# A change to a kernel

A Trainium2 kernel in raw Bass. Each change is traced through the code before it is run; then its result is given, and at the end why.

## The inputs

From the reference program:

~~~python
D_MODEL = 2048
BATCH = 1
SEQ = 256
DEPTH = 1
GMLP_WIDTH = 1024
GMLP_GROUPS = 8
GMLP_GROUP_DIM = GMLP_WIDTH // GMLP_GROUPS
CHUNK = 128
ATTN_HEADS = 8
HEAD_DIM = 128
ATTN_WIDTH = ATTN_HEADS * HEAD_DIM
Q_LORA_RANK = 512
IDX_HEADS = 16
IDX_HEAD_DIM = 64
IDX_ROPE_DIM = 32
INDEX_TOPK = 256
QUERY_BLOCK = 128
ROPE_THETA = 10000.0
FFN_HIDDEN = -(-8 * D_MODEL // (3 * 256)) * 256
N_MOD = 6
NORM_EPS = 1e-6
COL_UV = 0
COL_QLAT = COL_UV + 2 * GMLP_WIDTH
COL_K = COL_QLAT + Q_LORA_RANK
COL_V = COL_K + ATTN_WIDTH
COL_KIDX = COL_V + ATTN_WIDTH
COL_IDXW = COL_KIDX + IDX_HEAD_DIM
COL_GATE = COL_IDXW + IDX_HEADS
IN_COLS = COL_GATE + 2 * D_MODEL
DEPTH_2 = 2
N_A_LAYERS = DEPTH_2 // 2
N_B_LAYERS = DEPTH_2 - N_A_LAYERS
RMS_EPS = 1e-6
E_A = D_MODEL
POOL_WINDOWS = (2, 4, 8, 16)
N_POOL_GROUPS = len(POOL_WINDOWS)
POOL_GROUP_DIM = E_A // N_POOL_GROUPS
HEADS_PER_GROUP = D_MODEL // HEAD_DIM
DILATED_PAIRS = ((128, 1), (512, 4), (2048, 16))
NEG_INF = -1e30
def setup_inputs(seed=0):
    out = dict(first_inputs(seed))
    for name, value in second_inputs(seed + 1).items():
        if name != "x":
            out[name + "_2"] = value
    return out
def setup_inputs(seed=0):
    import zlib
    import numpy as np
    out = dict(_drawn_inputs(seed))
    spreads = {}
    factors = {'gmlp_ln_b': 8.0, 'kidx_ln_b': 5.438, 'norm_kv_2': 3.58, 'norm_b_2': 3.432}
    for name, (base, spread) in spreads.items():
        noise = np.random.default_rng([zlib.crc32(name.encode()), seed]).standard_normal(out[name].shape)
        drawn = base * np.exp(spread * noise) if base else spread * noise
        out[name] = __import__('jax').numpy.asarray(drawn.astype(out[name].dtype))
    for name, factor in factors.items():
        out[name] = (out[name] * factor).astype(out[name].dtype)
    return out
~~~

## The kernel

This version passes the check below. Parts that the changes do not touch are left out, as marked.

~~~python
from contextlib import ExitStack, contextmanager
import numpy as np
import concourse.bass as bass
from concourse import mybir
F32 = mybir.dt.float32
F32R = mybir.dt.float32r
BF16 = mybir.dt.bfloat16
ALU = mybir.AluOpType
ACT = mybir.ActivationFunctionType
AX_X = mybir.AxisListType.X
P = 128
TT = 2
T = TT * P
D = 2048
KD = D // P
N = 512
UNIT = 1024
RING = 4
# ... lines 19 to 36 left out
for _name, _cols in (("c", KD), ("b_mod", 96), ("g_pre_mix", KD), ("g_post_mix", KD), ("qlat_g", 4),
# ... lines 38 to 41 left out
GATE_M, SCALE_F, SHIFT_F, GATE_F = (4 * (START_BLOCKS + 4 * i) for i in range(4))
A_UNITS = 4 * 19 + 8 + 8 * 8 + 4 * 8 + 4 * 8 + FT * 16 + 4 * (FK // 2) + 4 * 20 + 3 * 32
Q_HEADS = 4
Q_TILES = HEADS2 // Q_HEADS * NG
B_UNITS = Q_TILES * 8
# ... lines 47 to 52 stand in the diff
(LATENT3, KIDX3, K3, V3, K3B, V3B, QI3, UV3, QI3B, UV3B, Q3, UU3, Q3B, UU3B, GATES0) = (
    PHASE3 + i for i in (0, 2, 3, 5, 7, 9, 11, 13, 15, 17, 19, 21, 23, 25, 27))
MERGE0, OUT0, FFN0 = GATES0 + 64, GATES0 + 96, GATES0 + 128
# ... lines 56 to 66 left out
START_LEAD = 2
START_AT = {}
for _q in range(QUARTERS - 1):
    for _kt in range(KD):
        _unit = START_LEAD + _kt * (KD - START_LEAD) // KD if _q == 0 else _kt
# ... lines 72 to 81 left out
NARROW = [q * PHASE + PHASE - 1 for q in range(QUARTERS - 1)] + [KIDX3]
TILES_BEFORE_GATES = (QUARTERS - 1) * PARTS + 12
# ... lines 84 to 103 left out
    def at(self, name, div=1):
        n = self.n.get(name, 0) // div
        step = self.steps.get(name, 0)
        if self.turn is None or not step:
            return n
        assert step % div == 0
        return self.turn * (step // div) + n
    def up(self, name, k=1, div=1):
        self.n[name] = self.n.get(name, 0) + k
        return self.at(name, div)
# ... lines 114 to 128 left out
def two_blocks(nc, x_in, fm_in, row_in, table_in, mask1_in, mask2_in, pool_in, ws_in, kidx_in,
               wa, wb, wc, out):
    with ExitStack() as ctx:
        def sem(name):
            return ctx.enter_context(nc.semaphore(name))
# ... lines 134 to 140 left out
        raw = sb("raw", [P, RING, UNIT])
        hi = sb("hi", [P, RING, UNIT], F32R)
        lo = sb("lo", [P, RING, UNIT], F32R)
# ... lines 144 to 151 left out
        modfm = sb("modfm", [P, 96])
        fA = sb("fA", [P, KD])
# ... lines 154 to 158 left out
        ones = sb("ones", [P, 1])
# ... lines 160 to 173 left out
        Hh = sb("Hh", [P, KD, T], F32R)
        Hl = sb("Hl", [P, KD, T], F32R)
        free = top[0]
        KB = 1024
# ... lines 178 to 192 left out
        xnT = sb("xnT", [P, KD, T], at=sg_at + 16 * KB)
# ... lines 194 to 213 left out
        macc = sb("macc", [P, 2, UNIT])
# ... lines 215 to 250 left out
        acc = ctx.enter_context(nc.psum_tensor("acc", [P, 4, N], F32))
        tb = ctx.enter_context(nc.psum_tensor("tb", [P, 4, N], F32))
# ... lines 253 to 256 left out
        x_tile = [sem(f"x_tile{tt}") for tt in range(TT)]
# ... lines 258 to 266 left out
        unit_split = sem("unit_split")
        hi_ready = sem("hi_ready")
# ... lines 269 to 278 left out
        in_hi = sem("in_hi")
        in_scaled = sem("in_scaled")
# ... lines 281 to 285 left out
        mod_read = sem("mod_read")
        mod_taken = sem("mod_taken")
# ... lines 288 to 312 left out
        fa_ready = sem("fa_ready")
# ... lines 314 to 322 left out
        def cols(start, n):
            return bass.ds(start, n) if not isinstance(start, int) else slice(start, start + n)
        def vec(name, k, n=1):
            return fm[:, cols(k + FM[name], n)]
        def late_sums(block):
            if block >= LATE_WIDE - 2:
                return (macc_end, macc_tok)[block % 2][:]
            return macc[:, block % 2, :]
# ... lines 331 to 338 left out
        def _(sp):
            sp.dma_start(fm[:], fm_in).then_inc(fm_loaded, 16)
            c = Counts()
            def load(src):
                s = c.slot("unit", RING)
                if c.n.get("unit", 0) >= RING:
                    sp.wait_ge(unit_split, c.at("unit") - (RING - 1))
                sp.dma_start(raw[:, s, 0:src.shape[-1]], src).then_inc(raw_loaded[s], 16)
                c.up("unit")
            def load_start(m):
                if m >= START_SLOTS:
                    sp.wait_ge(mod_used, m - START_SLOTS + 1)
                sp.dma_start(start_raw[m % START_SLOTS][:], wa[m]).then_inc(start_loaded[m % START_SLOTS], 16)
            def load_late(i):
                if i == 0:
                    sp.wait_ge(unit_used, RING + Q3B + 2)
                if i == 2:
                    sp.wait_ge(gmlp_ready, 4)
                if i >= LATE_SLOTS:
                    sp.wait_ge(mod_used, START_UNITS + i - LATE_SLOTS + 1)
                sp.dma_start(late_raw[i % LATE_SLOTS][:], wa[START_UNITS + i]).then_inc(late_loaded[i % LATE_SLOTS], 16)
            def stream(w, first, units):
                turns = (units - first) // RING
                with c.loop(sp, turns, unit=RING) as turn:
                    for j in range(RING):
# ... lines 364 to 372 stand in the diff
                    load_start(q * KD + kt)
                if unit in LATE:
                    load_late(LATE.index(unit))
# ... lines 376 to 379 left out
            for tt in range(TT):
                for i, q in enumerate((3, 2)):
                    sp.wait_ge(out_ready, 2 * tt + i + 1)
                    sp.dma_start(out[tt * P:(tt + 1) * P, q * N:(q + 1) * N], x[:, tt, q * N:(q + 1) * N]).then_inc(stored, 16)
            sp.wait_ge(stored, 3 * TT * 16)
# ... lines 385 to 390 stand in the diff
                               pattern=[[0, 8], [1, P]], channel_multiplier=-1).then_inc(ws_ready, 1)
            pool.wait_ge(rstd_ready, 3)
            for tt in range(TT):
                ins = pool.tensor_scalar(kn[:, tt, :], kx[:, tt, 0:IDIM], mv[:, tt, 0:1], rstd[:, tt:tt + 1],
                                         ALU.subtract, ALU.mult)
# ... lines 396 to 400 left out
            pool.tensor_tensor(kn[:], kn[:], both(1), ALU.add).then_inc(kn_step, 1)
# ... lines 402 to 409 left out
            pool.tensor_tensor(kd[:, :, 0:IROPE], kd[:, :, 0:IROPE], kr[:], ALU.add).then_inc(kn_step, 1)
# ... lines 411 to 414 left out
        def _(act):
            c = Counts()
            def split(units, n_wide=UNIT):
                for _ in range(units):
                    n = 4 * 80 if c.n.get("unit", 0) in NARROW else n_wide
                    c.up("raw", MODS.get(c.n.get("unit", 0), 0))
                    r, s = c.slot("raw", RING), c.slot("unit", RING)
                    act.wait_ge(raw_loaded[r], c.at("raw", RING) * 16 + 16)
                    c.up("raw")
                    act.wait_ge(unit_used, c.at("unit") + 1)
                    act.activation(hi[:, s, 0:n], raw[:, r, 0:n], ACT.Copy).then_inc(hi_ready, 1)
                    c.up("unit")
            def split_to(unit, n=UNIT):
                split(unit - c.n.get("unit", 0), n)
# ... lines 429 to 433 left out
            def take_hi(dst, k, b, gain=None, last=True):
                if gain is None:
                    ins = act.activation(dst[:, cols(k, 2), :], tb[:, b, :].rearrange("p (k t) -> p k t", k=2), ACT.Copy)
                else:
                    for j in range(2):
                        ins = act.activation(dst[:, cols(k + j, 1), :], tb[:, b:b + 1, j * T:(j + 1) * T], ACT.Copy,
                                             scale=gain(j))
# ... lines 441 to 446 left out
            def copy_tile(dst, k):
                for b in range(2):
                    act.wait_ge(tr_copy, c.up("copy"))
                    act.activation(dst[:, cols(k + 2 * b, 2), :], tb[:, b, :].rearrange("p (k t) -> p k t", k=2),
                                   ACT.Copy).then_inc(tb_free[b], 1)
            def read_out(dst_of, pair, func=ACT.Copy, scaled=False):
                for tt in range(TT):
                    ins = act.activation(dst_of(tt), acc[:, 2 * pair + tt, :], func,
                                         scale=rstd[:, tt:tt + 1] if scaled else 1.0)
                    ins.then_inc(acc_free[2 * pair + tt], 1)
            def square_tile(pair, col):
                tile_done(3)
                for tt in range(TT):
                    act.activation(junk[:, tt, :], acc[:, 2 * pair + tt, :], ACT.Square,
                                   accum_out=ssqp[:, tt, cols(col, 1)]).then_inc(evac, 1)
            def half_root(tt, base):
                act.wait_ge(half_squared, c.at("squared"))
                act.wait_ge(base_ready, base)
                act.activation(std[:, tt:tt + 1], ssqp[:, tt, 3:4], ACT.Sqrt, scale=1.0 / D, bias=var[:, tt:tt + 1])\
                    .then_inc(half_std, 1)
            def load_root():
                act.activation(best8[:, 0, 0:1], ones[:], ACT.Sqrt)
            def chunk(i):
                return slice(i * N, (i + 1) * N)
            def spread_rows(dst, rows):
                for q in rows:
                    b = 2 + q % 2
                    act.wait_ge(row_ready, c.up("row"))
                    act.activation(dst[:, q * N:(q + 1) * N], tb[:, b, :], ACT.Copy).then_inc(tb_free[b], 1)
# ... lines 476 to 483 left out
                act.wait_ge(unit_used, RING + unit + 1)
            def put_by(part):
                finished(2 + 2 * part + 1)
# ... lines 487 to 504 stand in the diff
            for tt in range(TT):
                act.wait_ge(x_tile[tt], 16)
                ins = act.activation(xn[:, tt, :], x[:, tt, :], ACT.Square, accum_out=ssq[:, tt:tt + 1])
# ... lines 508 to 510 left out
            for tt in range(TT):
                act.activation(xn[:, tt, :], x[:, tt, :], ACT.Copy, scale=rstd[:, tt:tt + 1]).then_inc(xn_ready, 1)
            for k in range(KD // 2):
                act.wait_ge(tr_copy, c.up("copy"))
                act.activation(xnT[:, 2 * k:2 * k + 2, :], tb[:, k % 3, :].rearrange("p (k t) -> p k t", k=2), ACT.Copy)\
# ... lines 516 to 523 stand in the diff
                at += n
            act.dma_start(mask1[:], mask1_in).then_inc(const_in, 16)
            for part in range(PARTS):
                split_to(2 * part + 7)
                if part == PARTS - 2:
                    scale_in(1)
                put_by(part)
            split_to(2 * PHASE - 1)
            scale_in(2)
            split_to(3 * PHASE - 1)
            scale_in(3)
            split_to(KIDX3)
            act.wait_ge(in_split, QUARTERS + 1)
# ... lines 537 to 548 left out
            act.activation(kxT[0:80, :], tb[0:80, 2, 0:T], ACT.Copy).then_inc(tb_free[2], 1)
            split_to(K3B)
            act.wait_ge(tr_copy, c.up("copy"))
            act.activation(kx[:], tb[:, 2, 0:TT * 80].rearrange("p (t n) -> p t n", t=TT), ACT.Copy).then_inc(tb_free[2], 1)
            split_to(K3B + 1)
            take_hi_tile(qlath, 0, lambda j: vec("qlat_g", j))
# ... lines 555 to 569 left out
            act.activation(kT2[0:64, 0, :], tb[0:64, 2, 0:T], ACT.Copy)
            act.activation(kT2[64:128, 1, :], tb[64:128, 2, 0:T], ACT.Copy).then_inc(tb_free[2], 1)
# ... lines 572 to 593 left out
            for upto in range(GATES0 + 10, MERGE0 + 6):
# ... lines 595 to 598 left out
                if since_exp == 0 and 0 <= exp_of < HEADS1:
                    for tt, at in ((0, slice(T, T + P)), (1, slice(0, T))):
                        act.wait_ge(att_ready, c.up("att"))
                        ins = act.activation(att1[:, at], att1[:, at], ACT.Exp, bias=nmax[:, tt:tt + 1],
                                             accum_out=esum[:, tt:tt + 1])
                    ins.then_inc(exp_ready, 1)
                if since_turn == 0 and 0 <= turn_of < HEADS1:
                    act.wait_ge(tr_copy, c.up("copy"))
                    act.activation(pt1[:], tb[:, 1, 0:384], ACT.Copy).then_inc(tb_free[1], 1)
# ... lines 608 to 619 left out
            for q in range(4):
                split_to(OUT0 + 7 + q)
                act.wait_ge(row_ready, c.up("row"))
                act.activation(gm1[:, q * N:(q + 1) * N], tb[:, 2, :], ACT.Copy).then_inc(tb_free[2], 1)
            for t in range(3):
# ... lines 625 to 628 left out
                if t == 1:
                    split_to(OUT0 + 25)
                    act.wait_ge(mod_used, START_UNITS + RING_LATE)
                    act.dma_start(x[:], x_in).then_inc(x_loaded, 16)
            split_to(FFN0)
            base = c.up("base", 3) - 3
            def square_out(tt):
                act.activation(junk[:, tt, :], acc[:, 2 + tt, :], ACT.Square, accum_out=ssqp[:, tt, 3:4]).then_inc(half_squared, 1)
# ... lines 637 to 655 left out
            def scaled_hi(kt, b, at):
                return act.activation(Hh[:, kt, :], tb[:, b, at:at + T], ACT.Identity, scale=fA[:, kt:kt + 1],
                                      bias=modfm[:, SHIFT_F + kt:SHIFT_F + kt + 1])
# ... lines 659 to 706 left out
            for tt in range(TT):
# ... lines 708 to 711 left out
                act.activation(junk[:, tt, :], acc[:, 2 + tt, :], ACT.Square, accum_out=ssqp[:, tt, 3:4]).then_inc(half_squared, 1)
# ... lines 713 to 726 left out
            for kt in range(2):
                act.wait_ge(tr_split, c.up("split"))
                act.activation(Hh[:, kt, :], tb[:, kt, 0:T], ACT.Copy, scale=vec("norm_a", kt)).then_inc(first_normed, 1)
# ... lines 730 to 786 left out
            def take_queries(n):
                b, g = divmod(n, NG)
                split_to(QUERIES_AT[n] + 5)
                for bank in range(2):
                    act.wait_ge(tr_copy, c.up("copy"))
                    k = 2 * bank * NG + g
                    act.activation(qT2[b % 2][:, k:k + NG + 1:NG, :], tb[:, bank, :].rearrange("p (k t) -> p k t", k=2), ACT.Copy)\
                        .then_inc(tb_free[bank], 1)
# ... lines 795 to 801 left out
            def take_keys(head):
                split_to(SCORES_AT[head] + 3 + 4)
                act.wait_ge(tr_copy, c.up("copy"))
                act.activation(pt2[:], tb[:, 3, 0:384], ACT.Copy).then_inc(tb_free[3], 1)
# ... lines 806 to 853 left out
            for i in range(3):
                split(8)
                n = c.up(f"acc{i % 2}")
# ... lines 857 to 865 left out
            for tt in range(TT):
# ... lines 867 to 871 left out
                for q in range(2):
                    act.activation(x[:, tt, q * N:(q + 1) * N], xg[:, tt, q * N:(q + 1) * N], ACT.Copy, scale=rstd[:, tt:tt + 1])\
# ... lines 874 to 877 left out
        def _(dve):
# ... lines 879 to 882 left out
            def split(units, n_wide=UNIT):
                for _ in range(units):
# ... lines 885 to 887 left out
                    for q, kt in START_AT.get(c.n.get("unit", 0), ()):
                        start_unit(q, kt)
                    if c.n.get("unit", 0) in LATE:
                        late_unit(LATE.index(c.n["unit"]))
                    r, s = c.slot("raw", RING), c.slot("unit", RING)
                    dve.wait_ge(hi_ready, c.up("unit"))
                    dve.tensor_tensor(lo[:, s, 0:n], raw[:, r, 0:n], hi[:, s, 0:n].bitcast(F32), ALU.subtract)\
                        .then_inc(unit_split, 1)
                    c.up("raw")
            def split_to(unit, n=UNIT):
                split(unit - c.n.get("unit", 0), n)
            def tile_done(ahead=RING):
                dve.wait_ge(unit_used, c.at("unit") + (RING - ahead))
            def late_unit(i):
                block, kt = i // KD, i % KD
                dst = late_sums(block)
# ... lines 904 to 910 stand in the diff
                    else:
                        dve.wait_ge(unit_split, c.n["late"])
                if block < LATE_WIDE - 2:
# ... lines 914 to 916 left out
                else:
                    s = c.slot("raw", RING)
                    dve.wait_ge(raw_loaded[s], c.at("raw", RING) * 16 + 16)
                    w = raw[:, s, :]
                if kt == 0:
                    ins = dve.tensor_scalar(dst, w, vec("c", kt), None, ALU.mult)
                else:
                    ins = dve.scalar_tensor_tensor(dst, w, vec("c", kt), dst, ALU.mult, ALU.add)
                if block < LATE_WIDE - 2:
                    ins.then_inc(mod_used, 1)
                else:
# ... lines 928 to 939 stand in the diff
            def inverse_root():
                dve.wait_ge(std_ready, c.up("std"))
                dve.reciprocal(rstd[:], std[:]).then_inc(rstd_ready, 1)
                dve.wait_ge(rstd_ready, c.n["std"])
            def rms(n):
                dve.tensor_scalar(var[:], ssq[:], 1.0 / n, EPS, ALU.mult, ALU.add).then_inc(var_ready, 1)
# ... lines 946 to 950 left out
            def base_of(tt):
                chain(dve.tensor_reduce(ssq[:, tt], ssqp[:, tt, 0:3], AX_X, ALU.add))
                dve.tensor_scalar(var[:, tt], ssq[:, tt], 1.0 / D, EPS, ALU.mult, ALU.add).then_inc(base_ready, 1)
            def chunk(i):
                return slice(i * N, (i + 1) * N)
            def sum_squares(parts=4):
                chain(dve.tensor_reduce(ssq[:], ssqp[:, :, 0:parts], AX_X, ALU.add))
            def layer_norm_stats(src, chunks):
# ... lines 959 to 965 left out
                dve.tensor_scalar(var[:], mv[:, :, 1:2].rearrange("p t a -> p (t a)"), EPS, None, ALU.add)\
                    .then_inc(var_ready, 1)
                inverse_root()
            def rotate(pair, dst, heads, dim, half, cos, sin, width=N, src=None):
# ... lines 970 to 972 left out
                for tt in range(TT):
                    at, tmp, o = h4(src(tt) if src else acc[:, 2 * pair + tt, 0:width]), h4(sgt[:, tt, 0:width]), h4(dst(tt))
# ... lines 975 to 981 left out
                    if src is None:
                        ins.then_inc(acc_free[2 * pair + tt], 1)
                for tt in range(TT):
                    tmp, o = h4(sgt[:, tt, 0:width]), h4(dst(tt))
                    ins = dve.tensor_tensor(o[:, :, 0:rot], o[:, :, 0:rot], tmp[:, :, 0:rot], ALU.add)
# ... lines 987 to 989 left out
            def take_lo(dst, src_hi, k, b, gain=None, last=True):
                if gain is None:
                    ins = dve.tensor_tensor(dst[:, cols(k, 2), :], tb[:, b, :].rearrange("p (k t) -> p k t", k=2),
                                            src_hi[:, cols(k, 2), :].bitcast(F32), ALU.subtract)
                else:
                    for j in range(2):
                        ins = dve.scalar_tensor_tensor(dst[:, cols(k + j, 1), :], tb[:, b:b + 1, j * T:(j + 1) * T], gain(j),
                                                       src_hi[:, cols(k + j, 1), :].bitcast(F32), ALU.mult, ALU.subtract)
                if last:
                    ins.then_inc(tb_free[b], 1)
            def take_lo_tile(dst, src_hi, k, gain=None, banks=(0, 1)):
                for i, b in enumerate(banks):
                    dve.wait_ge(tr_hi, c.up("hi"))
                    take_lo(dst, src_hi, k + 2 * i, b, gain and (lambda j, i=i: gain(2 * i + j)))
            def masked_scores(att, parts, tokens):
                for dst, scores, mask, free in parts:
                    ins = dve.scalar_tensor_tensor(dst, scores, SCALE, mask, ALU.mult, ALU.add)
# ... lines 1007 to 1011 left out
                    ins = dve.tensor_reduce(nmax[:, tt:tt + 1], att[:, at], AX_X, ALU.max, negate=True)
                    ins.then_inc(att_ready, 1)
                    dve.wait_ge(att_ready, c.up("att"))
# ... lines 1015 to 1021 stand in the diff
                s = m % START_SLOTS
                dve.wait_ge(start_loaded[s], 16 * (m // START_SLOTS + 1))
                if kt == 0:
                    ins = dve.tensor_scalar(dst, start_raw[s][:], vec("c", kt), None, ALU.mult)
                else:
                    ins = dve.scalar_tensor_tensor(dst, start_raw[s][:], vec("c", kt), dst, ALU.mult, ALU.add)
# ... lines 1028 to 1039 stand in the diff
                    ins = dve.tensor_scalar(h_now[:, j, :], xnT[:, j, :], fA[:, j:j + 1], modfm[:, 4 + j:5 + j], ALU.mult, ALU.add)
                chain(ins)
                dve.wait_ge(in_hi, i + 1)
                dve.tensor_tensor(Hl[:, k:k + 2, :], h_now[:, k:k + 2, :], Hh[:, k:k + 2, :].bitcast(F32), ALU.subtract)\
                    .then_inc(in_split, 1)
            def start_lo(q):
                dve.wait_ge(in_hi, q + 2)
                dve.tensor_tensor(Hl[:, 4 * q:4 * q + 4, :], xnT[:, 4 * q:4 * q + 4, :], Hh[:, 4 * q:4 * q + 4, :].bitcast(F32), ALU.subtract)\
                    .then_inc(in_split, 1)
# ... lines 1049 to 1063 stand in the diff
                dve.wait_ge(unit_used, RING + last + 1)
                for tt in range(TT):
                    dve.wait_ge(acc_free[2 * (part % 2) + tt], part // 2 + 2)
                    dve.tensor_tensor(part_at(part, tt), acc[:, 2 * pair + tt, :], part_at(part, tt), ALU.add)                        .then_inc(acc_free[2 * pair + tt], 1)
# ... lines 1068 to 1071 left out
            for q in range(1, QUARTERS - 1):
# ... lines 1073 to 1089 left out
            add_part(QUARTERS - 1, 0, 0, K3 + 1)
            for tt in range(TT):
                dve.wait_ge(acc_free[tt], (QUARTERS - 1) * PARTS // 2 + 2)
            rotate(None, lambda tt: tok[:, 1, tt, :], 4, HD, HD // 2, ropeC, ropeS, src=lambda tt: part_at(0, tt))
            split_to(V3B)
            take_lo_tile(qlatl, qlath, 0, lambda j: vec("qlat_g", j))
            split_to(V3B + 1)
            add_part(QUARTERS - 1, 2, 1, V3 + 1)
# ... lines 1098 to 1101 left out
            add_part(QUARTERS - 1, 1, 0, K3B + 1)
            split_to(QI3 + 2)
            add_part(QUARTERS - 1, 3, 1, V3B + 1)
            split_to(UV3 + 1)
            for tt in range(TT):
                dve.wait_ge(acc_free[tt], (QUARTERS - 1) * PARTS // 2 + 3)
# ... lines 1108 to 1118 left out
            def add_uv(part):
                last = UV3 + 4 * (part - 4) + 1
                add_part(QUARTERS - 1, part, 1, last)
# ... lines 1122 to 1129 left out
            for i in range(IH):
# ... lines 1131 to 1141 left out
                else:
                    ins = dve.scalar_tensor_tensor(score[:, keys[tt]], rl[:, tt, 0:w], weight(0), score[:, keys[tt]],
                                                   ALU.mult, ALU.add)
                chain(ins)
                dve.scalar_tensor_tensor(score[:, keys[tt]], rl[:, tt, w:2 * w], weight(1), score[:, keys[tt]],
                                         ALU.mult, ALU.add).then_inc(relu_read, 1)
# ... lines 1148 to 1152 left out
            for tt in range(TT):
                ins = dve.scalar_tensor_tensor(z[:, tt, 0:GW], z[:, tt, 0:GW], mv[:, tt, 0:1], ln_g[:], ALU.subtract, ALU.mult)
# ... lines 1155 to 1212 left out
            for k in range(6):
                split_to(TURN0 + k + 5)
                dve.wait_ge(tr_hi, c.up("hi"))
# ... lines 1216 to 1234 left out
            for k in range(2):
                split_to(MERGE0 + k + 5)
                dve.wait_ge(tr_hi, c.up("hi"))
# ... lines 1238 to 1243 left out
            def gated_tile(dst, gains, pair, col):
                for tt in range(TT):
                    dve.wait_ge(evac, c.up("evac"))
                    dve.tensor_tensor(dst[:, tt, cols(col, N)], acc[:, 2 * pair + tt, :], gains[:, cols(col, N)], ALU.mult)\
                        .then_inc(acc_free[2 * pair + tt], 1)
# ... lines 1249 to 1264 left out
            def add_out(tt):
                dve.wait_ge(half_squared, c.up("squared"))
                dve.tensor_tensor(mix[:, tt, 3 * N:], acc[:, 2 + tt, :], gm1[:, 3 * N:], ALU.mult).then_inc(acc_free[2 + tt], 1)
                half_inverse(rstd, tt)
                dve.wait_ge(acc_free[2 + tt], TILES_BEFORE_OUT // 2 + 3)
                for i in range(4):
                    dve.scalar_tensor_tensor(x[:, tt, chunk(i)], mix[:, tt, chunk(i)], rstd[:, tt:tt + 1], x[:, tt, chunk(i)],
                                             ALU.mult, ALU.add).then_inc(x2_ready, 1)
# ... lines 1273 to 1297 left out
            dve.wait_ge(tr_hi, c.up("hi"))
# ... lines 1299 to 1301 left out
            for k in range(1, KD // 2):
                dve.wait_ge(tr_hi, c.up("hi"))
# ... lines 1304 to 1308 left out
            def hidden(n, units=16):
                split(units - 2)
                tile_done(2)
                for tt in range(TT):
                    dve.tensor_tensor(tok[:, 0, tt, :], acc[:, 2 + tt, :], sgt[:, tt, :], ALU.mult).then_inc(acc_free[2 + tt], 1)
# ... lines 1314 to 1328 left out
            def add_chunk(tt, i):
                dve.scalar_tensor_tensor(x[:, tt, chunk(i)], fmix[:, tt, chunk(i)], rstd[:, tt:tt + 1], x[:, tt, chunk(i)],
                                         ALU.mult, ALU.add).then_inc(x3_ready, 1)
            def take_pair(k):
                dve.wait_ge(tr_hi, c.up("hi"))
                take_lo(Hl, Hh, 2 * k, (k + 1) % 4, lambda j: vec("norm_a", 2 * k + j))
            for tt in range(TT):
# ... lines 1336 to 1338 left out
                dve.tensor_tensor(fmix[:, tt, 3 * N:], acc[:, 2 + tt, :], gm2[:, 3 * N:], ALU.mult).then_inc(acc_free[2 + tt], 1)
# ... lines 1340 to 1344 left out
            for kt in range(2):
                dve.wait_ge(first_normed, kt + 1)
                dve.scalar_tensor_tensor(Hl[:, kt, :], tb[:, kt, 0:T], vec("norm_a", kt), Hh[:, kt, :].bitcast(F32),
                                         ALU.mult, ALU.subtract).then_inc(tb_free[kt], 1)
# ... lines 1349 to 1374 left out
            with c.loop(dve, 2, unit=16, raw=16, hi=4) as i:
                for e in range(2):
# ... lines 1377 to 1382 left out
                    for b in range(2):
                        k = t * 4 + 2 * b
                        dve.wait_ge(tr_hi, c.up("hi"))
# ... lines 1386 to 1497 left out
            for tt in range(TT):
# ... lines 1499 to 1502 left out
                dve.tensor_tensor(x[:, tt, n], acc[:, 2 + tt, :], x[:, tt, n], ALU.add).then_inc(acc_free[2 + tt], 1)
# ... lines 1504 to 1509 left out
        def _(pe):
            c = Counts()
            pe.sem_inc(unit_used, RING)
            pe.sem_inc(mod_read, 2)
# ... lines 1514 to 1516 left out
            def products(dst, h, l, k, s, kts, n, first, last):
                for i in range(kts):
                    for tt in range(TT):
                        a, b = h[:, k + i, tt * P:(tt + 1) * P], l[:, k + i, tt * P:(tt + 1) * P]
                        w = slice(i * n, (i + 1) * n)
                        pe.matmul(dst(tt), a, hi[:, s, w], start=first and i == 0, stop=False)
                        pe.matmul(dst(tt), a, lo[:, s, w], start=False, stop=False)
                        mm = pe.matmul(dst(tt), b, hi[:, s, w], start=False, stop=last and i == kts - 1)
                mm.then_inc(unit_used, 1)
            def open_tile(pair, n=N):
                for tt in range(TT):
                    pe.wait_ge(acc_free[2 * pair + tt], c.at(f"acc{pair}") + 1)
                c.up(f"acc{pair}")
                return lambda tt: acc[:, 2 * pair + tt, 0:n]
            def unit(dst, h, l, k, kts, n, first, last):
                s, u = c.slot("unit", RING), c.n.get("unit", 0)
                c.up("raw", 1 + MODS.get(u, 0))
                c.up("unit")
                pe.wait_ge(unit_split, c.at("raw"))
# ... lines 1536 to 1538 left out
            def tile(h, l, pair, units, n=N, kts=2, k=0, dst=None, before={}, after={}):
                if dst is None:
                    dst = open_tile(pair, n)
# ... lines 1542 to 1547 left out
            def tile_by_halves(h, l, pair, units):
                dst = open_tile(pair)
# ... lines 1550 to 1552 left out
                for i in range(units - RING, units):
                    held.append((i, c.slot("unit", RING), c.up("raw")))
                    c.up("unit")
                for tt in range(TT):
                    for i, s, split in held:
                        if tt == 0:
                            pe.wait_ge(unit_split, split)
                        for j in range(2):
                            a, b = h[:, 2 * i + j, tt * P:(tt + 1) * P], l[:, 2 * i + j, tt * P:(tt + 1) * P]
                            w = slice(j * N, (j + 1) * N)
                            pe.matmul(dst(tt), a, hi[:, s, w], start=False, stop=False)
                            pe.matmul(dst(tt), a, lo[:, s, w], start=False, stop=False)
                            mm = pe.matmul(dst(tt), b, hi[:, s, w], start=False, stop=i == units - 1 and j == 1)
# ... lines 1566 to 1569 left out
            def keep_warm(bank, n, h, l):
                for _ in range(n):
                    pe.matmul(acc[:, bank, :], h[:, 0, 0:P], l[:, 0:2, :].rearrange("p k t -> p (k t)"), start=True, stop=True)
            def read_out(pair):
                for tt in range(TT):
                    pe.wait_ge(acc_free[2 * pair + tt], c.at(f"acc{pair}") + 1)
# ... lines 1576 to 1595 left out
            def late_sum(block):
                if block == 0:
                    pe.wait_ge(relu_ready, IH)
                if block // 2 < LATE_WIDE - 2:
# ... lines 1600 to 1606 stand in the diff
                ins.then_inc(mod_read, 1)
                c.up("late")
            def spread(src, rows):
# ... lines 1610 to 1613 left out
                        ins = pe.transpose(tb[:, b, j * P:(j + 1) * P], src(4 * q + j).to_broadcast([P, P]), ident[:])
                    ins.then_inc(row_ready, 1)
            pe.wait_ge(ident_loaded, 16)
# ... lines 1617 to 1625 stand in the diff
                transpose_pair(lambda tt, j: xn[:, tt, (2 * k + j) * P:(2 * k + j + 1) * P], k % 3, tr_copy)
            def latent(q):
                for i in range(2):
                    if q == 0:
                        pe.wait_ge(in_split, i + 1)
                    unit(lambda tt: tb[:, tt, :], Hh, Hl, 4 * q + 2 * i, 2, N, q == i == 0, q == QUARTERS - 1 and i == 1)
            def index_unit(q):
                s, u = c.slot("unit", RING), c.n.get("unit", 0)
                c.up("raw", 1 + MODS.get(u, 0))
                c.up("unit")
                pe.wait_ge(unit_split, c.at("raw"))
                for i in range(4):
                    w, k = slice(i * 80, (i + 1) * 80), 4 * q + i
                    last = q == QUARTERS - 1 and i == 3
                    pe.matmul(tb[0:80, 2, 0:T], hi[:, s, w], Hh[:, k, :], start=q == i == 0, stop=False)
                    pe.matmul(tb[0:80, 2, 0:T], lo[:, s, w], Hh[:, k, :], start=False, stop=False)
                    mm = pe.matmul(tb[0:80, 2, 0:T], hi[:, s, w], Hl[:, k, :], start=False, stop=last)
                mm.then_inc(unit_used, 1)
            def part_tile(q, pair, before={}, after={}):
                dst = open_tile(pair)
# ... lines 1646 to 1661 left out
            for q in range(QUARTERS - 1):
# ... lines 1663 to 1692 left out
            q3 = QUARTERS - 1
            pe.wait_ge(in_split, QUARTERS + 1)
# ... lines 1695 to 1738 left out
            def output(head):
                taken(1)
                fill(2)
                vh = lambda tt: v[:, tt, cols(head * HD, HD)]
# ... lines 1743 to 1789 left out
            for t in range(3):
                tile(mergedh, mergedl, t % 2, 8, before={6: split_now} if t == 0 else {}, after=hooks if t == 0 else {})
            assert LATE_SUMS[2 * (LATE_WIDE - 2) - 1] < FFN0 - RING
# ... lines 1793 to 1799 stand in the diff
                    pe.wait_ge(xn_ready, TT + (3 if k < 2 else 4))
                else:
                    pe.wait_ge(xs_ready, 1 if k < 6 else 2)
# ... lines 1803 to 1826 left out
            with c.loop(pe, FT - FFN_MOD, unit=16, raw=16, acc0=1, acc1=1, tb0=1, tb1=1):
# ... lines 1828 to 1833 left out
            for t in range(4):
                if t == 0:
                    tile(hidh, hidl, 0, FK // 2, before={FK // 2 - 2: split_now}, after={1: last_hidden, 3: lambda: spread(lambda j: fG[:, j:j + 1], (2, 3))})
                elif t < 3:
# ... lines 1838 to 1844 stand in the diff
            def turn_x3(k):
                pe.wait_ge(x3_ready, 4 + k // 2 + 1)
                b = (k + 1) % 4
# ... lines 1848 to 1858 left out
            def pooling_group(g, before={}, after={}):
                def pooled():
                    pe.wait_ge(pool_loaded, 16)
                    read_out(0)
                    for b in range(2):
                        fill(2 + b)
                        for j in range(2):
                            us = lambda s: u[:, s, (2 * b + j) * P:(2 * b + j + 1) * P]
                            m = lambda at, n: poolM[:, cols(g, 1), at:at + n].rearrange("p a t -> p (a t)")
# ... lines 1868 to 1882 left out
            with c.loop(pe, 3, unit=20, raw=20, acc0=1, acc1=1, tb0=1, tb1=1, tb2=2, tb3=2) as g:
                pooling_group(g + 1, after={1: last_group})
            with c.loop(pe, 2, unit=16, raw=16, acc0=1, acc1=1, tb0=2, tb1=2):
# ... lines 1886 to 1896 left out
            with c.loop(pe, 3, unit=16, raw=16, acc0=1, acc1=1, tb0=1, tb1=1, tok=1):
# ... lines 1898 to 1972 left out
def _layout(a):
    w_mod, b_mod = a["w_mod"][0], a["b_mod"][0]
# ... lines 1975 to 1978 left out
    late = [m * D + b * UNIT for m in (gate_m, scale_f, shift_f, gate_f) for b in range(2)]
    wmod += [w_mod[:, at:at + UNIT].reshape(KD, P, UNIT) for at in late]
    b_mod = np.concatenate([b_mod[at:at + N] for at in blocks] + [b_mod[at:at + UNIT] for at in late])
# ... lines 1982 to 2017 left out
    stream, at, first = [wmod[0:RING_MODS], wa[0:min(MODS)]], RING_MODS, min(MODS)
    for unit in sorted(MODS):
        stream += [wa[first:unit], wmod[at:at + 1]]
        at, first = at + 1, unit
# ... lines 2022 to 2042 left out
~~~

## The check

Each version is built for the chip and then run in the instruction-level simulator with its race detector on. The run must end, and the outputs must be finite and agree with the reference within bounds. A version can fail by a data race, a semaphore race, a deadlock, NaN or inf, wrong values, a read of memory that it has not written, or a refusal by the build. The simulator fills memory that was never written with NaN and refuses most reads of bytes that still belong to an earlier tile. The race detector takes semaphore waits and drains, with what follows from them, as order. Queue order serves between TensorE's matmuls and transposes, except in the row-tile case below; on another engine it does not order a compute instruction's write after an earlier compute instruction's read, whatever the distance. It also counts as data races, when nothing orders them, two engines on one PSUM bank and 32-partition quadrant, reads included; two matmuls from different row tiles of one tiling mode into one bank and quadrant; and two Pool instructions in which different Q7 cores both read or both write the same 16 partitions, the cores being counted from each operand's start partition. A wait on an engine's compute instruction covers its earlier compute instructions. Most reads of SBUF or PSUM bytes last written under another tensor's name are refused, padding included.

## Change 1, to the kernel above

~~~diff
--- before.py
+++ after.py
@@ -47,6 +47,7 @@
 C_UNITS = 64
 QUARTERS = 4
 START_UNITS = QUARTERS * KD
+SUMS = QUARTERS + 1
 PHASE = 19
 PARTS = 8
 PHASE3 = (QUARTERS - 1) * PHASE
@@ -364,9 +365,10 @@
                         load(w[bass.ds(turn * RING + (first + j), 1)].rearrange("a p n -> (a p) n"))
                 for i in range(first + turns * RING, units):
                     load(w[i])
-            for tt in range(TT):
-                sp.dma_start(x[:, tt, :], x_in[:, tt, :]).then_inc(x_tile[tt], 16)
             for m in range(KD):
+                if m in (2, 4):
+                    tt = m // 2 - 1
+                    sp.dma_start(x[:, tt, :], x_in[:, tt, :]).then_inc(x_tile[tt], 16)
                 load_start(m)
             for unit in range(FFN0):
                 for q, kt in START_AT.get(unit, ()):
@@ -385,6 +387,8 @@
         @block.gpsimd
         def _(pool):
             pool.memset(ones[:], 1.0).then_inc(memory_set, 1)
+            pool.wait_ge(hi_ready, 1)
+            pool.tensor_tensor(lo[:, 0, :], raw[:, 0, :], hi[:, 0, :].bitcast(F32), ALU.subtract).then_inc(unit_split, 1)
             pool.wait_ge(row_loaded, 4 * 16)
             pool.memset(kT2[:], 0.0).then_inc(memory_set, 1)
             pool.affine_select(out=wsT[:], in_=wsT[:], compare_op=ALU.is_ge, fill=0.0, base=0,
@@ -487,18 +491,21 @@
                 for tt in range(TT):
                     b = 2 * (part % 2) + tt
                     act.activation(part_at(part, tt), acc[:, b, :], ACT.Copy).then_inc(acc_free[b], 1)
+            def scaled_in(k, dst):
+                shift = 8 * (k // 4) + 4 + k % 4
+                return act.activation(dst[:, k, :], xnT[:, k, :], ACT.Identity, scale=fA[:, k:k + 1], bias=modfm[:, shift:shift + 1])
+            def scale_pair(i):
+                act.wait_ge(fa_ready, i + 1)
+                for k in (2 * i, 2 * i + 1):
+                    ins = scaled_in(k, Hh)
+                ins.then_inc(in_hi, 1)
             def scale_in(q):
-                act.wait_ge(fa_ready, q + 1)
+                act.wait_ge(fa_ready, q + 2)
                 for k in range(4 * q, 4 * q + 4):
-                    shift = 8 * q + 4 + k % 4
-                    ins = act.activation(Hh[:, k, :] if q == 0 else xnT[:, k, :], xnT[:, k, :], ACT.Identity,
-                                         scale=fA[:, k:k + 1], bias=modfm[:, shift:shift + 1])
-                    if q == 0 and k % 2 == 1:
-                        ins.then_inc(in_hi, 1)
-                if q > 0:
-                    ins.then_inc(in_scaled, 1)
-                    act.wait_ge(in_scaled, q)
-                    act.activation(Hh[:, 4 * q:4 * q + 4, :], xnT[:, 4 * q:4 * q + 4, :], ACT.Copy).then_inc(in_hi, 1)
+                    ins = scaled_in(k, xnT)
+                ins.then_inc(in_scaled, 1)
+                act.wait_ge(in_scaled, q)
+                act.activation(Hh[:, 4 * q:4 * q + 4, :], xnT[:, 4 * q:4 * q + 4, :], ACT.Copy).then_inc(in_hi, 1)
             act.dma_start(ident[:], table_in[:, 0:P]).then_inc(ident_loaded, 16)
             act.wait_ge(memory_set, 1)
             load_root()
@@ -516,8 +523,10 @@
                     .then_inc(tb_free[k % 3], 1)
             for b in range(3):
                 act.wait_ge(tb_free[b], 1 + len(range(b, KD // 2, 3)))
-            split_to(START_LEAD)
-            scale_in(0)
+            split_to(1)
+            scale_pair(0)
+            split_to(2)
+            scale_pair(1)
             at = P
             for dst, n in ((ropeC, TT * HD), (ropeS, TT * HD), (iropeC, TT * IROPE), (iropeS, TT * IROPE)):
                 act.dma_start(dst[:], table_in[:, at:at + n].rearrange("p (a b) -> p a b", a=TT)).then_inc(const_in, 16)
@@ -904,7 +913,7 @@
                 if kt == 0:
                     summed = 2 * (block - 1 if block < LATE_WIDE - 2 else LATE_WIDE - 2)
                     if summed > 0:
-                        dve.wait_ge(mod_read, QUARTERS + 2 + summed)
+                        dve.wait_ge(mod_read, SUMS + 2 + summed)
                 else:
                     if block < LATE_WIDE - 2:
                         dve.wait_ge(mod_used, START_UNITS + i)
@@ -928,12 +937,12 @@
                     ins.then_inc(unit_split, 1)
                     c.n["late"] = c.up("raw")
             def add_up_block():
-                dve.wait_ge(mod_read, c.at("took") + (QUARTERS + 2 + 1))
+                dve.wait_ge(mod_read, c.at("took") + (SUMS + 2 + 1))
                 dve.tensor_reduce(modfm[:, cols(c.at("took") * 4 + START_BLOCKS * 4, 4)],
                                   tb[:, 3, :].rearrange("p (q s) -> p q s", q=4), AX_X, ALU.add).then_inc(mod_taken, 1)
                 c.up("took")
             def add_bias(start, n):
-                dve.wait_ge(mod_taken, c.at("took") + QUARTERS)
+                dve.wait_ge(mod_taken, c.at("took") + SUMS)
                 chain(dve.tensor_tensor(modfm[:, start:start + n], modfm[:, start:start + n], vec("b_mod", start, n), ALU.add))
             def gated_gain(gate, gain):
                 dve.tensor_tensor(fG[:], modfm[:, gate:gate + KD], vec(gain, 0, KD), ALU.mult).then_inc(gate_ready, 1)
@@ -1015,7 +1024,8 @@
             def start_unit(q, kt):
                 dst = macc[:, q % 2, :]
                 if kt == 0:
-                    dve.wait_ge(mod_read, q + 1)
+                    if q > 1:
+                        dve.wait_ge(mod_read, q + 2)
                 else:
                     dve.wait_ge(mod_used, q * KD + kt)
                 m = q * KD + kt
@@ -1028,12 +1038,21 @@
                 ins.then_inc(mod_used, 1)
             h_now = sgt[:].rearrange("p t (k n) -> p (t k) n", k=2)
             def start_input(q):
-                dve.wait_ge(mod_read, 2 + q + 1)
+                dve.wait_ge(mod_read, 2 + q + 2)
                 m, k = q * 8, q * 4
                 dve.tensor_tensor(modfm[:, m:m + 8], tb[:, 3, m:m + 8], vec("b_mod", m, 8), ALU.add).then_inc(mod_taken, 1)
-                dve.wait_ge(mod_taken, q + 1)
+                dve.wait_ge(mod_taken, q + 2)
                 dve.scalar_tensor_tensor(fA[:, k:k + 4], modfm[:, m:m + 4], 1.0, vec("g_pre_mix", k, 4),
                                          ALU.add, ALU.mult).then_inc(fa_ready, 1)
+            def start_pair_input(i):
+                k = 2 * i
+                pair = lambda ap: ap.rearrange("p (s k) -> p s k", s=2)[:, :, k:k + 2]
+                dve.wait_ge(mod_read, 2 + i + 1)
+                dve.tensor_tensor(pair(modfm[:, 0:8]), pair((tb, acc)[i][:, 3, 0:8]), pair(vec("b_mod", 0, 8)), ALU.add).then_inc(mod_taken, 1)
+                dve.wait_ge(mod_taken, i + 1)
+                dve.scalar_tensor_tensor(fA[:, k:k + 2], modfm[:, k:k + 2], 1.0, vec("g_pre_mix", k, 2),
+                                         ALU.add, ALU.mult).then_inc(fa_ready, 1)
+                dve.wait_ge(fa_ready, i + 1)
             def start_pair(i):
                 k = 2 * i
                 for j in range(k, k + 2):
@@ -1049,15 +1068,17 @@
             dve.wait_ge(fm_loaded, 16)
             for kt in range(KD):
                 start_unit(0, kt)
-                if kt == 1:
+                if kt == 3:
                     dve.wait_ge(ssq_ready, c.up("ssq"))
                     rms(D)
             for b in range(3):
                 dve.wait_ge(tb_free[b], 1 + len(range(b, KD // 2, 3)))
-            split_to(1)
-            start_input(0)
-            dve.wait_ge(fa_ready, 1)
+            start_pair_input(0)
             start_pair(0)
+            start_pair_input(1)
+            c.up("unit")
+            c.up("raw")
+            dve.wait_ge(unit_split, 1)
             split_to(2)
             start_pair(1)
             def add_part(q, part, pair, last):
@@ -1600,7 +1621,7 @@
                     pe.wait_ge(mod_used, START_UNITS + (block // 2 + 1) * KD)
                 if block >= LATE_BLOCKS - 4:
                     taken(3)
-                pe.wait_ge(mod_taken, c.at("late") + QUARTERS)
+                pe.wait_ge(mod_taken, c.at("late") + SUMS)
                 for q in range(4):
                     at = (block % 2 * 4 + q) * P
                     ins = pe.transpose(tb[:, 3, q * P:(q + 1) * P], late_sums(block // 2)[:, at:at + P], ident[:])
@@ -1617,9 +1638,12 @@
             pe.wait_ge(memory_set, 1)
             def start_sum(q):
                 pe.wait_ge(mod_used, (q + 1) * KD)
-                for j in range(8):
-                    ins = pe.matmul(tb[:, 3, cols(q * 8 + j, 1)], macc[:, q % 2, j * P:(j + 1) * P], ones[:],
+                for j in (0, 1, 4, 5, 2, 3, 6, 7) if q == 0 else range(8):
+                    bank = acc if q == 0 and j % 4 > 1 else tb
+                    ins = pe.matmul(bank[:, 3, cols(q * 8 + j, 1)], macc[:, q % 2, j * P:(j + 1) * P], ones[:],
                                     start=True, stop=True)
+                    if q == 0 and j == 5:
+                        ins.then_inc(mod_read, 1)
                 ins.then_inc(mod_read, 1)
             pe.wait_ge(xn_ready, TT)
             for k in range(KD // 2):
@@ -1793,7 +1817,7 @@
             tile_by_halves(mergedh, mergedl, 1, 8)
             read_out(0)
             keep_warm(0, 27, mergedh, mergedl)
-            pe.wait_ge(mod_taken, c.at("late") + QUARTERS)
+            pe.wait_ge(mod_taken, c.at("late") + SUMS)
             split_by = []
             def turn_x(k):
                 if k < 4:
@@ -1838,7 +1862,7 @@
                     tile(hidh, hidl, t % 2, FK // 2)
                 else:
                     tile_by_halves(hidh, hidl, 1, FK // 2)
-            pe.wait_ge(mod_taken, c.at("late") + QUARTERS)
+            pe.wait_ge(mod_taken, c.at("late") + SUMS)
             read_out(0)
             keep_warm(0, 9, hidh, hidl)
             split_by = []
~~~

### Trace

1. The diff, hunk by hunk.
- `SUMS = QUARTERS + 1` = 5.
- SP: the `x_tile` DMAs move to m = 2 and m = 4 of the `load_start` loop.
- Pool: a new `wait_ge(hi_ready, 1)` and a subtract `raw[:,0]`, `hi[:,0]` → `lo[:,0]`, incrementing `unit_split`.
- ACT: `scaled_in`, `scale_pair` (waits `fa_ready` i+1, increments `in_hi`), `scale_in` waits q+2.
- ACT order: `split_to(1)`, `scale_pair(0)`, `split_to(2)`, `scale_pair(1)`.
- DVE late waits on `mod_read` and `mod_taken`: QUARTERS → SUMS.
- `start_unit`: the kt == 0 wait applies only for q > 1, at q+2.
- `start_input` waits raised by one. New `start_pair_input` reads `tb[:,3]` (i=0) or `acc[:,3]` (i=1) and writes `modfm` and `fA`.
- DVE: `rms(D)` moves to kt == 3. Unit 0 is skipped through `c.up` and `wait_ge(unit_split, 1)`.
- PE: `mod_taken` waits use SUMS. `start_sum(0)` is split over `tb` bank 3 and `acc` bank 3, with two `mod_read` increments.

2. SP order: `load_start(0)`, `(1)`, x0, `(2)`, `(3)`, x1, `(4)`, and so on. START_SLOTS is not printed. `load_start(m)` waits `mod_used >= m - START_SLOTS + 1`, which for m ≤ 4 needs only `start_unit(0, kt)` with kt ≤ 3. DVE first needs x at `ssq_ready`, after kt = 3. Both x DMAs are issued before `load_start(4)`, so no cycle forms.

3. `mod_read` starts at 2. `start_sum(0)` makes it 3 (after j = 5) and then 4 (after j = 7). Sums 1, 2 and 3 give 5, 6 and 7, which is SUMS + 2.
- `start_pair_input` waits 3 and 4, and `start_input(q)` waits q+4 = 5, 6, 7. Each matches its producer.
- `start_unit(2,0)` overwrites `macc[:,0]` after 4, when all eight q = 0 matmuls are done. `start_unit(3,0)` waits 5, the sum that read `macc[:,1]`.
- `start_unit(1,0)` is the first writer of `macc[:,1]`. The dropped waits (1 and 2) were already met by the initial 2.
- `mod_taken` and `fa_ready` reach 1 and 2 from the pairs and 3, 4, 5 from the quarters. That matches q+2 and SUMS.
- `in_hi` gets 1 and 2 from the pairs, as before.

4. Columns. j = 0, 1, 4, 5 go to `tb[:,3]` and j = 2, 3, 6, 7 to `acc[:,3]`. `pair` views 8 columns as (2,4). For i = 0 it reads {0,1,4,5} of `tb`, and for i = 1 it reads {2,3,6,7} of `acc`. These are exactly the written columns. `fA[:,k:k+2]` reads `modfm` k, k+1. The shifts are 4+k, in `scaled_in` and in `modfm[:, 4 + j]`. While DVE reads `tb` bank 3 at `mod_read` 3, PE's remaining matmuls target `acc` bank 3, a different bank. Each read has one PSUM input.

5. Does PE reopen `acc` bank 3 before DVE's new read finishes? The first pair-1 tile comes after `latent(0)`, whose second unit waits `in_split >= 2`. That increment comes from `start_pair(1)`, which DVE issues after `start_pair_input(1)` and its wait `mod_taken >= 2`. The read is therefore covered. The call order at lines 1646 to 1692 is left out.

6. Is the Pool subtract ordered?
- Reads: `hi_ready >= 1` follows ACT's copy, which followed `raw_loaded[0]`, so both `raw` and `hi` are ordered.
- Operands: all three start at partition 0 in SBUF, so each Q7 core keeps its own 16 partitions. The neighbouring memsets touch `ones` and `kT2`, which are other tensors.
- Output type: `lo` is F32R. Whether the builder accepts that as a GpSimd output is not shown, and the Trainium skill does not say.
- Width and ring position: NARROW begins at 18, so unit 0 is full width. `MODS` at unit 0 is not printed.

7. `unit_split` now has two incrementing engines. Pool gives the first increment. DVE waits `unit_split >= 1` before `split_to(2)`, so every DVE increment follows Pool's. PE's wait for 1 and SP's wait for 1 (unit 4: 4 − 3) can only be met by Pool. No semaphore race forms there.

8. Pool is now held until `hi_ready` reaches 1. ACT's `wait_ge(memory_set, 1)` is met by the `ones` memset, issued before that wait, and the `kT2` increment comes later on the same queue. ACT reaches `split_to(1)` after the transposes. The transposes need `rstd` and the `tb_free` counts, and `split_to(1)` needs `raw_loaded[0]`; none of these come from Pool. `load(unit 0)` follows `load_start(15)`, which needs only `mod_used`.

9. Cycles across ACT and DVE.
- ACT runs hi 1, waits `fa_ready` 1, gives `in_hi` 1, runs hi 2, waits `fa_ready` 2, gives `in_hi` 2.
- DVE runs `mod_read` 3, `fa_ready` 1, waits `in_hi` 1, `in_split` 1, `mod_read` 4, `fa_ready` 2, `unit_split` 1, waits `hi_ready` 2, waits `in_hi` 2.
- Each wait has a producer that is not behind it.
- `start_sum(0)` needs `mod_used` 16, which DVE gives first.

10. Shared SBUF in the pairs. `start_pair_input(1)` writes `modfm` {2,3,6,7} and `fA` 2:4, while ACT's `scale_pair(0)` reads `fA` 0:2 and `modfm` 4,5. These bytes are disjoint. The DVE read-after-write cases are closed by `wait_ge(mod_taken, i + 1)` and `wait_ge(fa_ready, i + 1)`. `xnT` reads on DVE follow the `tb_free` waits.

11. Skipping unit 0 on DVE also skips `START_AT.get(0)`. For q = 0, `_unit = 2 + kt*14//16`, running 2 to 15, so it is never 0. For q = 1 and 2, `_unit = kt` starts at 0. The lines that form the key (72 onward) are left out. In the printed code, `start_unit(2,0)` needs sum 0 only, so the key cannot be derived from these lines. The skipped prologue of `split` (885 to 887) is also unseen.

12. The moved `rms`. The `inverse_root` that follows is not printed next to it. ACT waits x1, squares, and gives `ssq_ready`. DVE stalls after kt = 3, while SP has already issued x1 (step 2). The stall ends.

13. Weighing. The counts on `mod_read`, `mod_taken`, `fa_ready`, `in_hi` and `unit_split` agree, and no printed line shows an unordered access or a cycle. The riskiest new access is DVE's read of `acc[:,3,0:8]`. It is ordered after the PE write by `dve.wait_ge(mod_read, 2 + i + 1)` and before reuse through `pe.wait_ge(in_split, i + 1)`. The remaining doubts rest on unseen matter: an F32R output on GpSimd, and the unit-0 entries of `START_AT`. The forecast is a pass, with a build refusal of the Pool subtract as the likeliest alternative.

Verdict before the run: it passes the check (chance of passing: 66 in 100).

### Result

The version passed the check. It also gave the right result on a Trainium2 chip.

## Why change 1 passed

A near version failed with a data race:

~~~text
PsumBankConflict: PSUM bank conflict (core 0): DVE READ(tb) and the earlier PE WRITE(tb) both use PSUM bank 7, partitions 0-31, and nothing orders them: the earlier instruction is PE instruction #103 and engine DVE is only synchronized with PE instructions through #99.
Prior Instruction I-8354 :  PE Matmult out=[dt.float32@tb_set+1543:[[2048, 128], [1, 1]]] in=[dt.float32@ones_65_set:[[1, 128], [1, 1]], dt.float32@macc_111_set+896:[[2048, 128], [1, 128]]] start_tensor_calc=True stop_tensor_calc=True tile_size=(128, 128) tile_position=(0, 0)  update:S[mod_read]++1
[cut]
~~~

From that version to this one:

~~~diff
--- before.py
+++ after.py
@@ -1049,5 +1049,5 @@
                 pair = lambda ap: ap.rearrange("p (s k) -> p s k", s=2)[:, :, k:k + 2]
                 dve.wait_ge(mod_read, 2 + i + 1)
-                dve.tensor_tensor(pair(modfm[:, 0:8]), pair(tb[:, 3, 0:8]), pair(vec("b_mod", 0, 8)), ALU.add).then_inc(mod_taken, 1)
+                dve.tensor_tensor(pair(modfm[:, 0:8]), pair((tb, acc)[i][:, 3, 0:8]), pair(vec("b_mod", 0, 8)), ALU.add).then_inc(mod_taken, 1)
                 dve.wait_ge(mod_taken, i + 1)
                 dve.scalar_tensor_tensor(fA[:, k:k + 2], modfm[:, k:k + 2], 1.0, vec("g_pre_mix", k, 2),
@@ -1640,5 +1640,6 @@
                 pe.wait_ge(mod_used, (q + 1) * KD)
                 for j in (0, 1, 4, 5, 2, 3, 6, 7) if q == 0 else range(8):
-                    ins = pe.matmul(tb[:, 3, cols(q * 8 + j, 1)], macc[:, q % 2, j * P:(j + 1) * P], ones[:],
+                    bank = acc if q == 0 and j % 4 > 1 else tb
+                    ins = pe.matmul(bank[:, 3, cols(q * 8 + j, 1)], macc[:, q % 2, j * P:(j + 1) * P], ones[:],
                                     start=True, stop=True)
                     if q == 0 and j == 5:
~~~

The most fragile place is the split of `start_sum(0)`. `ins.then_inc(mod_read, 1)` at `j == 5` releases DVE after four of the eight matmuls, so `start_pair_input(0)` reads `tb[:, 3, 0:8]` while j = 2, 3, 6, 7 may still be writing.

In the near version all eight matmuls wrote `tb[:, 3, ...]`. The message names that pair: DVE is synchronized "through #99", and the PE write is #103, four instructions later. #103 reads `macc_111_set+896` (7·128) into `tb_set+1543` (3·512 + 7), so it is j = 7.

The columns read, {0,1,4,5}, are disjoint from the columns {2,3,6,7} still being written. The deciding rule is stated in the message and in the Trainium skill, "PSUM — Partial Sum Buffer": two engines must not use one bank and quadrant unordered, even at different columns. By that page, such accesses raise a collision error and mostly corrupt the reads when they overlap in time; no chip run of the near version is shown.

`bank = acc if q == 0 and j % 4 > 1 else tb` moves j = 2, 3, 6, 7 to `acc` bank 3. `(tb, acc)[i]` reads them there only after `dve.wait_ge(mod_read, 2 + i + 1)` reaches 4, the increment on the last matmul. Matmuls complete in program order, so each increment covers the earlier ones.

The trace in hindsight. Step 4 decided it: the matmuls after the first `mod_read` increment "target `acc` bank 3, a different bank". 

Steps resting on left-out lines:
- Step 2: START_SLOTS.
- Step 5: the order of `latent(0)` and the first pair-1 tile.
- Step 6: `MODS` at unit 0.
- Step 8: the place of `load(unit 0)` after `load_start(15)`.
- Step 11: the `START_AT` key and the prologue of `split`.
- Step 12: `inverse_root`.

The pass settles that the build accepts the F32R output of the Pool subtract. It also settles that skipping unit 0 on DVE lost no needed `start_unit` call. The chip run gave the right result.

To carry over. When a change adds an earlier semaphore increment inside a run of matmuls so that another engine can start reading PSUM, list the bank and quadrant of every matmul after that increment. Disjoint columns of the same bank do not separate them from the reader.
